# A change to a kernel

A Trainium2 kernel in raw Bass. Each change is traced through the code before it is run; then its result is given, and at the end why.

## The inputs

From the reference program:

~~~python
D_MODEL = 1024
BATCH = 1
SEQ = 512
DEPTH = 2
DEC_BATCH = 1
DEC_SEQ = 64
PAST_LEN = 256
CHUNK = 64
N_A = DEPTH // 2
N_B = DEPTH - N_A
POOL_WINDOWS = (2, 4, 8, 16)
POOL_GROUPS = len(POOL_WINDOWS)
POOL_WIDTH = D_MODEL // 2
POOL_GROUP_DIM = POOL_WIDTH // POOL_GROUPS
POOL_HIST = max(POOL_WINDOWS) - 1
FOX_HEAD_DIM = 64
FOX_WIDTH = D_MODEL // 2
FOX_HEADS = FOX_WIDTH // FOX_HEAD_DIM
MEM_TOKENS = 256
MEM_HEADS = 4
MEM_WIDTH = D_MODEL // 2
MEM_HEAD_DIM = MEM_WIDTH // MEM_HEADS
MIX_WIDTH = POOL_WIDTH + MEM_WIDTH
D_FF = ((8 * D_MODEL // 3 + 255) // 256) * 256
Q_BLOCK = 128
EPS = 1e-6
FORGET_BIAS_INIT = 3.0
FOX_SCALE = FOX_HEAD_DIM ** -0.5
MEM_SCALE = MEM_HEAD_DIM ** -0.5
kernel_name = 'yoco_pool_fox_stream_step'
_drawn_inputs = setup_inputs
def setup_inputs(seed: int = 0) -> dict:
    key = jax.random.key(seed)
    ks = iter(jax.random.split(key, 40))
    D = D_MODEL
    def nrm(shape, scale=1.0):
        return scale * jax.random.normal(next(ks), shape, jnp.float32)
    def gain(shape):
        return 1.0 + nrm(shape, 0.05)
    inp = {}
    inp['x_prompt'] = nrm((BATCH, SEQ, D))
    inp['x_sample'] = nrm((DEC_BATCH, DEC_SEQ, D))
    inp['state_pool'] = nrm((N_A, DEC_BATCH, POOL_HIST, POOL_WIDTH))
    inp['cache_fox_k'] = nrm((DEC_BATCH, PAST_LEN, FOX_HEADS, FOX_HEAD_DIM))
    inp['cache_fox_v'] = nrm((DEC_BATCH, PAST_LEN, FOX_HEADS, FOX_HEAD_DIM))
    inp['cache_fox_logf'] = jax.nn.log_sigmoid(FORGET_BIAS_INIT + nrm((DEC_BATCH, PAST_LEN, FOX_HEADS)))
    inp['cache_mem_k'] = nrm((DEPTH, DEC_BATCH, MEM_TOKENS, MEM_HEADS, MEM_HEAD_DIM))
    inp['cache_mem_v'] = nrm((DEPTH, DEC_BATCH, MEM_TOKENS, MEM_HEADS, MEM_HEAD_DIM))
    inp['mem_prompt'] = nrm((BATCH, MEM_TOKENS, D))
    inp['g_mix'] = gain((DEPTH, D))
    inp['w_in'] = nrm((DEPTH, D, MIX_WIDTH), D ** -0.5)
    inp['w_out'] = nrm((DEPTH, MIX_WIDTH, D), MIX_WIDTH ** -0.5)
    inp['q_norm_mem'] = gain((DEPTH, MEM_HEAD_DIM))
    inp['g_mem'] = gain((DEPTH, D))
    inp['w_mem_kv'] = nrm((DEPTH, D, 2 * MEM_WIDTH), D ** -0.5)
    inp['k_norm_mem'] = gain((DEPTH, MEM_HEAD_DIM))
    inp['w_pool'] = nrm((N_A, POOL_GROUPS, POOL_GROUP_DIM, POOL_GROUP_DIM), POOL_GROUP_DIM ** -0.5)
    inp['pool_scale'] = 1.0 + nrm((N_A, POOL_WIDTH), 0.1)
    inp['q_norm_fox'] = gain((N_B, FOX_HEAD_DIM))
    inp['g_kv'] = gain((D,))
    inp['w_kv'] = nrm((D, 2 * FOX_WIDTH + FOX_HEADS), D ** -0.5)
    inp['k_norm_fox'] = gain((FOX_HEAD_DIM,))
    inp['b_f'] = FORGET_BIAS_INIT + nrm((FOX_HEADS,), 0.1)
    inp['g_ffn'] = gain((DEPTH, D))
    inp['w_gu'] = nrm((DEPTH, D, 2 * D_FF), D ** -0.5)
    inp['w_down'] = nrm((DEPTH, D_FF, D), D_FF ** -0.5)
    return inp
def setup_inputs(seed=0):
    import zlib
    import numpy as np
    out = dict(_drawn_inputs(seed))
    spreads = {}
    factors = {'cache_fox_logf': 7.337, 'q_norm_mem': 8.0, 'q_norm_fox': 7.929}
    for name, (base, spread) in spreads.items():
        noise = np.random.default_rng([zlib.crc32(name.encode()), seed]).standard_normal(out[name].shape)
        drawn = base * np.exp(spread * noise) if base else spread * noise
        out[name] = __import__('jax').numpy.asarray(drawn.astype(out[name].dtype))
    for name, factor in factors.items():
        out[name] = (out[name] * factor).astype(out[name].dtype)
    return out
~~~

## The kernel

This version passes the check below. Parts that the changes do not touch are left out, as marked.

~~~python
from contextlib import ExitStack
import numpy as np
import concourse.bass as bass
from concourse import mybir
F32 = mybir.dt.float32
F32R = mybir.dt.float32r
BF16 = mybir.dt.bfloat16
ACT = mybir.ActivationFunctionType
ALU = mybir.AluOpType
AX = mybir.AxisListType
P = 128
EPS = 1e-6
WINDOWS = (2, 4, 8, 16)
NEG = -1.0e38
RAW_SLOTS = 4
SPLIT_SLOTS = 2
def at(base, per=0, i=0):
    if isinstance(i, int) or per == 0:
        return base + (per * i if per else 0)
    return i * per + base
class Step:
    def __init__(self, kind=None, p=None, g=None, view=None, ncol=None, moving=None, evac=None, c=None,
# ... lines 23 to 26 left out
        self.kind = kind
# ... lines 28 to 38 left out
        self.buf = buf
        self.width = width
# ... lines 41 to 43 left out
        self.block = block
# ... lines 45 to 66 left out
        self.last = last
# ... lines 68 to 70 left out
def encoder_kernel(nc, ins, outs):
    x_prompt, x_sample = ins["x_prompt"], ins["x_sample"]
    D = x_prompt.shape[2]
    L = x_prompt.shape[1]
    LS = x_sample.shape[1]
    T = L + LS
    KC = D // P
    DEPTH = ins["w_in"].shape[0]
    FF = ins["w_down"].shape[1]
    FC = FF // P
    MT_TOK = ins["mem_prompt"].shape[1]
    MK = MT_TOK // P
    HIST = ins["state_pool"].shape[2]
    PAST = ins["cache_fox_k"].shape[1]
    PK = PAST // P
    FH = ins["cache_fox_k"].shape[2]
    FD = ins["cache_fox_k"].shape[3]
    W2 = D // 2
    HC = W2 // P
    HALF = T // 2
    TT = L // P
    NT = TT + 1
    assert L % P == 0 and LS == 64 and DEPTH == 2 and HC == 4 and FD == 64 and FC % 2 == 0
    assert TT == 4 and MK == 2 and PK == 2 and HALF <= 512
    SUB = [(FC + 3 - s) // 4 for s in range(4)]
    SUB0 = [sum(SUB[:s]) for s in range(4)]
    assert sum(SUB) == FC and max(SUB) <= KC
    steps = []
    count = {"panel": 0, "acc": 0, "job": 0, "sq": 0, "xs": 0, "ys": 0, "unit": 0, "normed": 0, "store": 0,
             "zero": 0, "win": 0, "r": 0, "h": 0, "rm": 0, "msq": 0, "pool": 0, "bank": 0}
    panel_shape = []
    units_before, sq_of_norm, branch_bank = {}, {}, {}
    def take(what, n=1):
        count[what] += n
        if what == "job":
            for m in range(count["job"] - n, count["job"]):
                units_before[m] = count["unit"]
        return count[what] - n
    def add(kind, **f):
        s = Step(kind=kind, **f)
        steps.append(s)
        return s
    def panel(view, nk, ncol=P):
        p = take("panel")
        panel_shape.append((nk, ncol))
        return p
    def group(view, ncol, moving, evac, **f):
        p = panel(view, KC, ncol)
        g = take("acc")
        add("group", p=p, g=g, view=view, ncol=ncol, moving=moving, **f)
        add("evac", p=p, g=g, evac=evac, **f)
        return g
    def square(buf, c, g, width):
        return add("square", s=take("sq"), buf=buf, c=c, g=g, width=width).s
    def norm(s, buf, c, gain, width, block):
        n = add("norm", s=s, m=take("job"), n=take("normed"), buf=buf, c=c, gain=gain,
                width=width, block=block, layer=layer).n
        sq_of_norm[n] = s
        return n
    def turn(name, **f):
        return add("turn", name=name, m=take("job"), **f).m
    def store(name, **f):
        return add("store", name=name, o=take("store"), **f).o
    def resid(layer, which, nsub, pbase):
        f = dict(units=count["unit"], layer=layer, which=which, nsub=nsub, p=pbase, g=take("acc", KC), o=count["store"],
                 final=layer == DEPTH - 1 and which == "down", body=4 if nsub == 1 else 2)
        if f["final"]:
            f.update(m=take("job", KC))
        else:
            f.update(xs=take("xs", KC), s=take("sq", KC), z=take("zero"), rjob=rjob[0])
        add("resid", **f)
    rjob = [0]
    marks = {}
    def colsof(w, n0, n1):
        return lambda: w[:, :, n0:n1]
# ... lines 146 to 153 left out
        def chunk(kind, tiles, c, pairs):
            bank = take("bank")
            for n, pair in enumerate(pairs):
                units = []
                for h, t in pair:
                    keys = MT_TOK if kind == "mem" else (P * (t + 1) if t < TT else PAST + LS)
                    per = 1 if kind == "mem" else 2
                    units.append(Step(kind="unit", att=kind, u=take("unit"), h=h, t=t, c=h // per, e=h % per, per=per,
                                      nq=P if t < TT else LS, nk=keys, layer=layer, j=bank))
                twos.append(Step(kind="two", rows=units, first=not twos, last=n == len(pairs) - 1, layer=layer,
                                 j=bank, c=c, t=tiles, att=kind))
            return bank
        for kind, heads in branches:
# ... lines 167 to 175 left out
        before = dict(jobs=count["job"], s=count["sq"], g=count["acc"])
# ... lines 177 to 197 left out
        def spread(n):
            for _ in range(min(n, len(fill))):
                fill.pop(0)()
        def normed_head(kind, c, g, width, then=None):
            def squares(turn_):
                s = square(kind, c, g, width)
                norms.append(lambda: norm(s, kind, c, kind, width, kind in ("fq", "fk")))
                if then is not None:
                    thens.append(then)
            return squares
# ... lines 208 to 234 left out
        def mem_split(c):
            return lambda: add("mem_split", layer=layer, c=c, s=take("msq"), jobs=marks["memt", layer])
# ... lines 237 to 250 left out
                    def windows(turn_):
                        pn = take("pool")
                        add("windows", c=c, n=pn, g=count["acc"], o=take("win", c + 4))
                        def product_(turn_):
                            add("pool", c=c, m=take("job"), y=take("ys"), n=pn)
                        pend.append((turn_ + 1, product_, "pool"))
# ... lines 257 to 276 left out
            def make(c=c, kind=kind):
                g = group(colsof(w_mem[layer], c * P, (c + 1) * P), P, "m", kind, c=c % HC,
                          first=c == 0, xs=layer * KC, layer=layer)
                if kind == "mk":
                    pend.append((now + 1, normed_head("mk", c, g, MT_TOK,
                                                      lambda n_: lambda turn_: turn("mk", c=c, n=n_, layer=layer)), "sq"))
                else:
                    pend.append((now + 1, lambda turn_: turn("mv", c=c % HC, g=g, layer=layer), "turn"))
# ... lines 285 to 304 left out
                    def stored(n_):
                        def turned(turn_):
                            m = turn("fk", c=c, n=n_)
                            store("fk", c=c, m=m)
                        return turned
# ... lines 310 to 314 left out
                        def gates(turn_):
                            turn("gate", g=g)
                            add("log_sigmoid", m=count["job"])
                            store("logf")
                            turn("cfk")
                            turn("cmk", layer=layer)
                            pend.append((turn_ + 2, lambda t_: add("cumsum", m=take("job")), "cumsum"))
# ... lines 322 to 347 left out
    NPANEL = count["panel"]
    GATE_STEPS = 8
    F_STEPS = 7
    DVE_CONSTS = 6 + sum(w - 1 for w in WINDOWS)
    base = 16640
    ctx = ExitStack()
    with ctx:
        def place(name, shape, dt, offset):
            return nc.alloc_sbuf_tensor_at(name, shape, dt, offset=offset)
        XB = KC * T * 4
# ... lines 358 to 365 left out
        X = place("X", [P, KC, T], F32, o_x)
        XH = place("XH", [P, KC, T], F32R, o_xh)
        XL = place("XL", [P, KC, T], F32R, o_xh + XB)
        HH = place("HH", [P, FC, T], F32R, o_hh)
        HL = place("HL", [P, FC, T], F32R, o_hl)
        RAW = place("RAW", [P, RAW_SLOTS, KC, P], F32, o_raw)
        WH = place("WH", [P, SPLIT_SLOTS, KC, P], F32R, o_wh)
        WL = place("WL", [P, SPLIT_SLOTS, KC, P], F32R, o_wl)
        top = [o_e]
        def small(name, shape, dt):
            size = 2 if dt == BF16 else 4
            for n in shape[1:]:
                size *= n
            size = (size + 31) // 32 * 32
            t = place(name, shape, dt, top[0])
            top[0] += size
            assert top[0] <= 229344, name
            return t
        R = small("R", [P, T], F32)
        RM = small("RM", [P, MT_TOK], F32)
        SQ = small("SQ", [P, 2, T], F32)
        ACC = small("ACC", [P, T], F32)
        TG = small("TG", [P, T], F32)
        TU = small("TU", [P, T], F32)
        TGU = [TG, TU]
        MSQ = [slice(0, MT_TOK), slice(MT_TOK, 2 * MT_TOK)]
        IDENT = small("IDENT", [P, P], F32)
        ONES = small("ONES", [P, P], F32)
        BLK = small("BLK", [P, P], F32)
        IDB = small("IDB", [P, P], BF16)
        MASK = small("MASK", [P, P], BF16)
        NVEC = 8 * 7 + 4 + HC + 2
        VROW = small("VROW", [NVEC, P], F32)
        VEC = small("VEC", [P, NVEC], F32)
        GQ = small("GQ", [P, 4], F32)
        BF = small("BF", [FH, 1], F32)
        EPSC = small("EPSC", [P, 2], F32)
        INVC = small("INVC", [P, HC, 16], F32)
        STAT = small("STAT", [P, 3, 4], F32)
        FP = small("FP", [96, L + PAST + LS], BF16)
        NFP = small("NFP", [96, L + PAST + LS], BF16)
        CL = small("CL", [P, PK, FH], F32)
        G_MIX, G_FFN, G_KV, G_MEM = 0, 16, 32, 40
        QN_M, KN_M, PSC, QN_F, KN_F = 56, 58, 60, 64, 65
        a0 = o_hh + XB
        b0 = o_hl + XB
        c0 = o_xh
        MB = KC * MT_TOK * 4
        MH = place("MH", [P, KC, MT_TOK], F32R, a0)
        ML = place("ML", [P, KC, MT_TOK], F32R, b0)
        MTR = place("MTR", [P, KC, MT_TOK], F32, a0 + MB)
        MRAW = place("MRAW", [P, MK, D], F32, b0 + MB)
        UW = HIST + L + HIST + LS
        U = place("U", [P, HC, UW], F32, a0 + 2 * MB)
        FQ = place("FQ", [P, HC, T], F32, a0 + 2 * MB)
        o_l3 = a0 + 2 * MB + HC * UW * 4
        L3 = place("L3", [P, NT + PK, 96], F32, o_l3)
        WP = place("WP", [P, HC, P], F32, o_l3)
        TRI = place("TRI", [P, L], F32, o_l3 + (NT + PK) * 96 * 4)
        assert o_l3 + (NT + PK) * 96 * 4 + L * 4 <= o_hl
        ZQ = place("ZQ", [P, HC, T], F32, b0 + 2 * MB)
        o_cfv = b0 + 2 * MB + HC * T * 4
        CFV = place("CFV", [P, PK, W2], F32, o_cfv)
        HRAW = place("HRAW", [HIST, W2], F32, o_cfv)
        SEL = place("SEL", [96, FH, P], BF16, o_cfv + PK * W2 * 4)
        assert o_cfv + PK * W2 * 4 + FH * P * 2 <= o_raw
        PR = place("PR", [P, 6, 512], F32, a0)
        FT = place("FT", [96, L + PAST + LS], F32, a0)
        PT = place("PT", [P, 4, 512], F32, b0)
        STG = [place("STG0", [P, NT, P], F32, b0 + MB + 4096), place("STG1", [P, NT, P], F32, a0 + MB + 4096)]
        CMK = place("CMK", [P, MK, W2], F32, a0 + MB)
        CFK = place("CFK", [P, PK, W2], F32, a0 + MB + 4096)
        PST = place("PST", [HIST, 2, W2], F32, a0 + MB + 4096)
        CMV = place("CMV", [P, MK, W2], F32, b0 + MB)
        XR = place("XR", [P, TT, D], F32, o_hh)
        XRS = place("XRS", [LS, D], F32, o_hl)
        FK = place("FK", [P, HC, T], F32, c0)
        PW = place("PW", [P, 2, UW], F32, o_hl + XB // 2)
        o_vt = c0 + HC * T * 4
        VT = place("VT", [P, NT, W2], F32, o_vt)
        MKTOK = place("MKTOK", [P, MK, W2], F32, o_vt)
        PD = place("PD", [P, 2, T], F32, o_hh + XB // 2)
        o_c1 = o_vt + NT * W2 * 4
        CFKT = place("CFKT", [P, HC, PAST], F32, o_c1)
        MKT = place("MKT", [P, HC, MT_TOK], F32, o_c1 + 4096)
        MV = place("MV", [P, MK, W2], F32, o_c1 + 8192)
        CMKT = place("CMKT", [P, HC, MT_TOK], F32, o_c1 + 12288)
        YST = [place(f"YST{k}", [P, NT, P], F32, c0 + k * NT * P * 4) for k in range(2)]
        assert o_c1 + 16384 <= o_hh
        LG = small("LG", [P, 6, NT, FH], F32)
        ACCP = ctx.enter_context(nc.psum_tensor("ACCP", [P, 2, 2, 512], F32))
        MISC = ctx.enter_context(nc.psum_tensor("MISC", [P, 2, 2, 512], F32))
        def sem(name):
            return ctx.enter_context(nc.semaphore(name))
        raw_loaded = [sem(f"raw_loaded{i}") for i in range(RAW_SLOTS)]
        hi_ready, lo_ready = sem("hi_ready"), sem("lo_ready")
        panel_used, acc_free = sem("panel_used"), sem("acc_free")
        misc_done, misc_free = sem("misc_done"), sem("misc_free")
        sq_ready, sq_free = sem("sq_ready"), sem("sq_free")
        msq_ready, msq_free = sem("msq_ready"), sem("msq_free")
        half_taken = sem("half_taken")
        xh_ready, xl_ready = sem("xh_ready"), sem("xl_ready")
        yh_ready, yl_ready = sem("yh_ready"), sem("yl_ready")
        mh_ready, ml_ready = sem("mh_ready"), sem("ml_ready")
        r_ready, rm_ready = sem("r_ready"), sem("rm_ready")
        ln_done = sem("ln_done")
# ... lines 472 to 484 left out
        consts, consts_dve = sem("consts"), sem("consts_dve")
# ... lines 486 to 493 left out
        block = ctx.enter_context(nc.Block())
        def halves(w):
            return [(0, w)] if w <= 512 and w != T else [(0, HALF), (HALF, T)]
        def moving_of(kind):
            return {"x": (XH, XL, xl_ready, T), "y": (HH, HL, yl_ready, T),
                    "m": (MH, ML, ml_ready, MT_TOK)}[kind]
        def scores_bank(r):
            return MISC[0:r.nq, (r.u // 2) % 2, r.u % 2]
        def turned_bank(r, g):
            return ACCP[:, g % 2, r.u % 2]
        def values_bank(j, layer):
            return ACCP[:, (attend_g[layer] + 1) % 2, j % 2]
        attend_g = {s.two.layer: s.g for s in steps if s.kind == "scores"}
        BUF = {"q": ZQ, "fq": FQ, "mk": MKT, "fk": FK}
        def r_scale(act, a, m, r):
            for k, (lo, hi) in enumerate(halves(T)):
                a.activation(R[:, lo:hi], MISC[:, m % 2, k, 0:hi - lo], ACT.Ln, bias=EPSC[:, 0:1], scale=1.0 / D)\
                    .then_inc(misc_free if k else ln_done, 1)
            act.wait_ge(misc_free, m + 1)
            a.activation(R[:], R[:], ACT.Exp, scale=-0.5).then_inc(r_ready, 1)
# ... lines 514 to 564 left out
        def pool(s, dve, v):
            dve.wait_ge(yh_ready, s.y + 1)
            dve.wait_ge(misc_free, s.m + 1)
            v.tensor_tensor(HL[:, s.c], PD[:, s.n % 2], HH[:, s.c], ALU.subtract).then_inc(yl_pooled, 1)
        def scale_probs(two, dve, v):
            u, nq = two.rows[0].u, two.rows[0].nq
            dve.wait_ge(probs_ready, u + 2)
            v.reciprocal(STAT[0:nq, 2, u % 4:u % 4 + 2], STAT[0:nq, 1, u % 4:u % 4 + 2]).then_inc(recip_ready, 1)
            dve.wait_ge(recip_ready, u // 2 + 1)
            for r in two.rows:
                pr = PR[0:nq, r.u % 6, 0:r.nk]
                v.tensor_scalar(pr, pr, STAT[0:nq, 2, r.u % 4:r.u % 4 + 1], None, ALU.mult).then_inc(probs_normed, 1)
        VECTORS = [(G_MIX, G_MIX + 16, ins["g_mix"].rearrange("l (k p) -> (l k) p", p=P)),
# ... lines 578 to 583 left out
        def _(sp):
            def load(p, src, per=0, i=0):
                nk, ncol = panel_shape[p]
                src = src if not callable(src) else src()
                if p >= RAW_SLOTS:
                    sp.wait_ge(lo_ready, at(p - RAW_SLOTS + 1, per, i))
                sp.dma_start(RAW[:, p % RAW_SLOTS, 0:nk, 0:ncol], src).then_inc(raw_loaded[p % RAW_SLOTS], 16)
            for tt in range(TT):
                sp.dma_start(XR[:, tt], x_prompt[0, tt * P:(tt + 1) * P]).then_inc(xin_loaded[tt], 16)
                if tt == 0:
                    sp.dma_start(XRS[:], x_sample[0]).then_inc(xin_loaded[TT], 16)
            for n0, n1, src in VECTORS[4:]:
                sp.dma_start(VROW[n0:n1], src).then_inc(vec_loaded, 16)
            for e in range(2):
                sp.dma_start(VROW[QN_F:QN_F + 1, e * FD:(e + 1) * FD], ins["q_norm_fox"]).then_inc(vec_loaded, 16)
                sp.dma_start(VROW[KN_F:KN_F + 1, e * FD:(e + 1) * FD], ins["k_norm_fox"].rearrange("(a d) -> a d", a=1)).then_inc(vec_loaded, 16)
            load(0, next(s for s in steps if s.p == 0 and s.kind == "group").view)
            sp.wait_ge(xin_loaded[TT - 1], 16)
            for s in steps:
                if s.kind == "group":
                    if s.p:
                        load(s.p, s.view)
                elif s.kind == "resid" and s.which == "out":
                    with sp.Fori(0, KC // 4) as i:
                        cols = [sp.snap(i * (4 * P) + k * P) for k in range(4)]
                        for k in range(4):
                            load(s.p + k, w_out[s.layer][:, :, bass.ds(cols[k], P)], 4, i)
                elif s.kind == "resid":
                    with sp.Fori(0, KC) as i:
                        col = sp.snap(i * P)
                        for k in range(4):
                            load(s.p + k, w_down[s.layer][:, SUB0[k]:SUB0[k] + SUB[k], bass.ds(col, P)], 4, i)
                    if s.final:
                        sp.wait_ge(misc_free, s.m + KC)
                        sp.dma_start(outs["y_prompt"][0].rearrange("(t p) d -> p t d", p=P)[:, :, D - P:D],
                                     YST[1][:, 0:TT]).then_inc(y_last_stored, 16)
                elif s.kind == "up":
                    with sp.Fori(0, FC // 2) as i:
                        cols = [sp.snap(i * (2 * P) + (k // 2) * P + (k % 2) * FF) for k in range(4)]
                        for k in range(4):
                            load(s.p + k, w_gu[s.layer][:, :, bass.ds(cols[k], P)], 4, i)
# ... lines 625 to 641 left out
            def out(dst, src, stored):
                gp.dma_start(dst, src).then_inc(stored, 16)
# ... lines 644 to 708 left out
        def _(act):
# ... lines 710 to 712 left out
            def split_hi(q, per=0, i=0):
                if q >= NPANEL:
                    return
                nk, ncol = panel_shape[q]
                act.wait_ge(raw_loaded[q % RAW_SLOTS], at(16 * (q // RAW_SLOTS + 1), 4 * per, i))
                if q >= SPLIT_SLOTS:
                    act.wait_ge(panel_used, at(q - SPLIT_SLOTS + 1, per, i))
                a.activation(WH[:, q % SPLIT_SLOTS, 0:nk, 0:ncol], RAW[:, q % RAW_SLOTS, 0:nk, 0:ncol],
                             ACT.Copy).then_inc(hi_ready, 1)
            a.preload_act_table_set("natural_log_exp_and_others")
            for s in steps:
# ... lines 724 to 727 left out
                elif s.kind == "turn":
# ... lines 729 to 742 left out
                    elif s.name == "hist":
                        src = ps[:, 0, 0:HC * 16].rearrange("p (k t) -> p k t", t=16)[:, :, 0:HIST]
                        a.activation(U[:, :, HIST + L:2 * HIST + L], src, ACT.Copy).then_inc(misc_free, 1)
                    elif s.name == "mk":
                        a.activation(MKTOK[:, :, s.c * P:(s.c + 1) * P],
                                     ps[:, 0, 0:MT_TOK].rearrange("p (t c) -> p t c", c=P), ACT.Copy).then_inc(misc_free, 1)
                    elif s.name == "mv":
                        a.activation(MV[:, :, s.c * P:(s.c + 1) * P],
                                     ps[:, 0, 0:MT_TOK].rearrange("p (t c) -> p t c", c=P), ACT.Copy).then_inc(misc_free, 1)
                    elif s.name in ("cmk", "cfk"):
                        dst = CMKT if s.name == "cmk" else CFKT
# ... lines 754 to 767 left out
                    elif s.name == "gate":
                        act.wait_ge(consts_dve, DVE_CONSTS)
                        a.activation(LG[:, 1, 0:TT], ps[:, 0, 0:TT * FH].rearrange("p (t h) -> p t h", h=FH), ACT.Copy).then_inc(ln_done, 1)
                        a.activation(LG[0:LS, 1, TT], ps[0:LS, 0, TT * FH:NT * FH], ACT.Copy).then_inc(misc_free, 1)
                elif s.kind == "square":
# ... lines 773 to 775 left out
                    else:
                        act.wait_ge(misc_free, NT + 1)
                        src = X[:, s.c]
                    if s.s >= 2:
                        act.wait_ge(sq_free, s.s - 1)
                    a.activation(SQ[:, s.s % 2, 0:s.width], src, ACT.Square).then_inc(sq_ready, 1)
                elif s.kind == "split_x0":
                    act.wait_ge(misc_free, NT + 1)
                    a.activation(XH[:, s.c], X[:, s.c], ACT.Copy, scale=VEC[:, G_MIX + s.c:G_MIX + s.c + 1]).then_inc(xh_ready, 1)
                elif s.kind == "split_kv":
                    a.activation(HH[:, s.c], X[:, s.c], ACT.Copy, scale=VEC[:, G_KV + s.c:G_KV + s.c + 1]).then_inc(yh_ready, 1)
                elif s.kind == "mem_split":
                    act.wait_ge(misc_free, s.jobs)
                    if s.s >= 2:
                        act.wait_ge(msq_free, s.s - 1)
                    a.activation(TU[:, MSQ[s.s % 2]], MTR[:, s.c], ACT.Square).then_inc(msq_ready, 1)
                    v = G_MEM + KC * s.layer + s.c
                    a.activation(MH[:, s.c], MTR[:, s.c], ACT.Copy, scale=VEC[:, v:v + 1]).then_inc(mh_ready, 1)
                elif s.kind in ("r", "rm"):
                    act.wait_ge(misc_done, s.m + 1)
                    if s.kind == "r":
                        r_scale(act, a, s.m, s.r)
                    else:
                        a.activation(RM[:], MISC[:, s.m % 2, 0, 0:MT_TOK], ACT.Ln, bias=EPSC[:, 0:1], scale=1.0 / D).then_inc(misc_free, 1)
                        act.wait_ge(misc_free, s.m + 1)
                        a.activation(RM[:], RM[:], ACT.Exp, scale=-0.5).then_inc(rm_ready, 1)
                elif s.kind == "norm":
                    act.wait_ge(misc_done, s.m + 1)
                    n = FD if s.block else P
                    hv = halves(s.width)
# ... lines 806 to 808 left out
                    act.wait_ge(misc_free, s.m + 1)
                    a.activation(SQ[:, s.s % 2, 0:s.width], SQ[:, s.s % 2, 0:s.width], ACT.Exp, scale=-0.5).then_inc(inv_ready, 1)
                elif s.kind == "pool":
                    act.wait_ge(misc_done, s.m + 1)
                    scale = VEC[:, PSC + s.c:PSC + s.c + 1]
                    for k, (lo, hi) in enumerate(halves(T)):
                        a.activation(HH[:, s.c, lo:hi], MISC[:, s.m % 2, k, 0:hi - lo], ACT.Copy, scale=scale).then_inc(yh_ready if k else ln_done, 1)
                    for k, (lo, hi) in enumerate(halves(T)):
                        a.activation(PD[:, s.n % 2, lo:hi], MISC[:, s.m % 2, k, 0:hi - lo], ACT.Copy, scale=scale).then_inc(misc_free if k else ln_done, 1)
                elif s.kind == "log_sigmoid":
                    act.wait_ge(gate_steps, 1)
# ... lines 820 to 865 left out
                    def take_y(k, turn_, i, s=s):
                        act.wait_ge(misc_done, at(s.m + turn_ + 1, s.body, i))
                        if turn_ >= 0:
                            if not isinstance(i, int) or i or turn_ > 1:
                                act.wait_ge(y_stored[k], at(32 * (turn_ // 2), 32, i))
                        elif not isinstance(i, int) or i > 1:
                            act.wait_ge(y_stored[k], at(-32, 32, i))
                        ps = MISC[:, (s.m + turn_) % 2]
                        a.activation(YST[k][:, 0:TT], ps[:, 0].rearrange("p (t c) -> p t c", c=P), ACT.Copy).then_inc(ln_done, 1)
                        a.activation(YST[k][0:LS, TT], ps[0:LS, 1, 0:P], ACT.Copy).then_inc(misc_free, 1)
# ... lines 876 to 904 left out
                elif s.kind == "up":
                    def up_body(i, first, last, s=s):
                        for k in range(4):
                            if last:
                                split_hi(s.p + 4 * i + k + 2)
                            else:
                                split_hi(s.p + k + 2, 4, i)
                            if first and k == 0:
                                act.wait_ge(misc_done, s.m + 1)
                                r_scale(act, a, s.m, s.r)
                                a.preload_act_table_set("silu_and_others")
                            j = i * 2 + k // 2
                            if k % 2 == 0:
                                act.wait_ge(acc_free, at(s.g + k + 1, 4, i))
                                a.activation(TG[:], TG[:], ACT.Silu).then_inc(silu_done, 1)
                            else:
                                act.wait_ge(h_ready, at(s.j + k // 2 + 1, 2, i))
                                a.activation(HH[:, j], TU[:], ACT.Copy).then_inc(hh_ready, 1)
                    up_body(0, True, False)
                    with act.Fori(1, FC // 2 - 1) as i:
                        up_body(i, False, False)
                    up_body(FC // 2 - 1, False, True)
                    a.preload_act_table_set("natural_log_exp_and_others")
        @block.vector
        def _(dve):
            v = nc.vector
            v.memset(ONES[:], 1.0).then_inc(consts_dve, 1)
            v.memset(BLK[:], 0.0).then_inc(consts_dve, 1)
            v.memset(EPSC[:], EPS).then_inc(consts_dve, 1)
            v.memset(LG[:], 0.0).then_inc(consts_dve, 1)
            dve.wait_ge(consts_dve, 2)
            v.memset(BLK[0:FD, 0:FD], 1.0).then_inc(consts_dve, 1)
            v.memset(BLK[FD:P, FD:P], 1.0).then_inc(consts_dve, 1)
            for gi, w in enumerate(WINDOWS):
                for t in range(w - 1):
                    v.memset(INVC[:, gi, t:t + 1], 1.0 / (t + 1)).then_inc(consts_dve, 1)
            v.memset(U[:, :, 0:HIST], 0.0).then_inc(pads_ready, 1)
            def split_lo(q, per=0, i=0):
                if q >= NPANEL:
                    return
                nk, ncol = panel_shape[q]
                dve.wait_ge(hi_ready, at(q + 1, per, i))
                v.tensor_tensor(WL[:, q % SPLIT_SLOTS, 0:nk, 0:ncol], RAW[:, q % RAW_SLOTS, 0:nk, 0:ncol],
                                WH[:, q % SPLIT_SLOTS, 0:nk, 0:ncol], ALU.subtract).then_inc(lo_ready, 1)
            def split_lo_x(dst, x, gain, hi):
                return v.scalar_tensor_tensor(dst, x, gain, hi, ALU.mult, ALU.subtract)
            def sum_squares(q, width, first, acc, per=0, i=0):
                dve.wait_ge(sq_ready, at(q + 1, per, i))
                if first:
                    return v.tensor_copy(acc, SQ[:, q % 2, 0:width]).then_inc(sq_free, 1)
                dve.wait_ge(sq_free, at(q, per, i))
                return v.tensor_tensor(acc, acc, SQ[:, q % 2, 0:width], ALU.add).then_inc(sq_free, 1)
            for s in steps:
                if s.kind == "first_panel":
                    split_lo(s.p)
                elif s.kind == "group":
                    split_lo(s.p + 2)
                elif s.kind == "square" and s.g is None:
                    sum_squares(s.s, T, s.c == 0, ACC[:])
                elif s.kind == "split_x0":
                    dve.wait_ge(xh_ready, s.xs + 1)
                    split_lo_x(XL[:, s.c], X[:, s.c], VEC[:, G_MIX + s.c:G_MIX + s.c + 1], XH[:, s.c]).then_inc(xl_ready, 1)
                elif s.kind == "split_kv":
                    dve.wait_ge(yh_ready, s.ys + 1)
                    split_lo_x(HL[:, s.c], X[:, s.c], VEC[:, G_KV + s.c:G_KV + s.c + 1], HH[:, s.c]).then_inc(yl_ready, 1)
                elif s.kind == "mem_split":
                    dve.wait_ge(msq_ready, s.s + 1)
                    if s.c == 0:
                        v.tensor_copy(TG[:, 0:MT_TOK], TU[:, MSQ[s.s % 2]]).then_inc(msq_free, 1)
                    else:
                        dve.wait_ge(msq_free, s.s)
                        v.tensor_tensor(TG[:, 0:MT_TOK], TG[:, 0:MT_TOK], TU[:, MSQ[s.s % 2]], ALU.add).then_inc(msq_free, 1)
                    dve.wait_ge(mh_ready, KC * s.layer + s.c + 1)
                    vv = G_MEM + KC * s.layer + s.c
                    split_lo_x(ML[:, s.c], MTR[:, s.c], VEC[:, vv:vv + 1], MH[:, s.c]).then_inc(ml_ready, 1)
                elif s.kind == "norm":
# ... lines 981 to 984 left out
                    if s.n == 0:
                        dve.wait_ge(gate_act, 2)
                    v.scalar_tensor_tensor(b, b, gain, SQ[:, s.s % 2, 0:s.width], ALU.mult, ALU.mult).then_inc(sq_free, 1)
                elif s.kind == "evac":
                    evac(s, dve, v)
# ... lines 990 to 993 left out
                elif s.kind == "log_sigmoid":
# ... lines 995 to 997 left out
                    dve.wait_ge(gate_act, 3)
                    v.tensor_scalar(LG[:, 4], LG[:, 3], 1.0, None, ALU.add).then_inc(gate_steps, 1)
                    dve.wait_ge(gate_steps, 2)
                    v.scalar_tensor_tensor(LG[:, 3], LG[:, 4], -1.0, LG[:, 3], ALU.add, ALU.subtract).then_inc(gate_steps, 1)
                    v.reciprocal(LG[:, 2], LG[:, 4]).then_inc(gate_steps, 1)
                    dve.wait_ge(gate_steps, 4)
# ... lines 1004 to 1018 left out
                    def link(ins):
                        n[0] += 1
                        ins.then_inc(f_steps, 1)
                        dve.wait_ge(f_steps, n[0])
# ... lines 1023 to 1081 left out
                elif s.kind == "up":
                    def up_body(i, first, last, s=s):
                        for k in range(4):
                            if last:
                                split_lo(s.p + 4 * i + k + 2)
                            else:
                                split_lo(s.p + k + 2, 4, i)
                            if first and k == 0:
                                dve.wait_ge(r_ready, s.r + 1)
                            j = i * 2 + k // 2
                            dve.wait_ge(panel_used, at(s.p + k + 1, 4, i))
                            dst = TG if k % 2 == 0 else TU
                            for hf, (lo, hi) in enumerate(halves(T)):
                                v.tensor_tensor(dst[:, lo:hi], ACCP[:, (s.g + k) % 2, hf, 0:hi - lo], R[:, lo:hi],
                                                ALU.mult).then_inc(acc_free if hf else half_taken, 1)
                            if k % 2:
                                dve.wait_ge(acc_free, at(s.g + k + 1, 4, i))
                                dve.wait_ge(silu_done, at(s.j + k // 2 + 1, 2, i))
                                v.tensor_tensor(TU[:], TG[:], TU[:], ALU.mult).then_inc(h_ready, 1)
                                dve.wait_ge(hh_ready, at(s.j + k // 2 + 1, 2, i))
                                v.tensor_tensor(HL[:, j], TU[:], HH[:, j], ALU.subtract).then_inc(hl_ready, 1)
                    up_body(0, True, False)
                    with dve.Fori(1, FC // 2 - 1) as i:
# ... lines 1105 to 1107 left out
        def _(pe):
            t = nc.tensor
            def product(p, g, nk, ncol, hi, lo, width, k0, first, last, per=0, i=0, ready=None, r=None, order=None):
                pe.wait_ge(lo_ready, at(p + 1, per, i))
                q = p % SPLIT_SLOTS
# ... lines 1113 to 1125 left out
            def misc_ready(m, per=0, i=0):
                if m >= 2 or per:
                    pe.wait_ge(misc_free, at(m - 1, per, i))
                if units_before.get(m, 0):
                    pe.wait_ge(probs_ready, units_before[m])
                    pe.wait_ge(pt_ready, units_before[m])
            def turn_blocks(m, blocks):
                for k, (dst, src, n) in enumerate(blocks):
                    last = t.transpose(dst, src, IDENT[0:n, 0:n])
                last.then_inc(misc_done, 1)
            def sums(m, mat, src, width):
                hv = halves(width)
                for k, (lo, hi) in enumerate(hv):
                    last = t.matmul(MISC[:, m % 2, k, 0:hi - lo], mat[:], src[:, lo:hi], start=True, stop=True)
                last.then_inc(misc_done, 1)
            def sum_of_squares(s):
                misc_ready(s.m)
                pe.wait_ge(sq_free, s.s)
                sums(s.m, ONES, ACC, T)
            pe.wait_ge(consts, 6)
            pe.wait_ge(consts_dve, DVE_CONSTS)
            for s in steps:
                if s.kind == "group":
                    hi, lo, sem_, width = moving_of(s.moving)
                    if s.g >= 2:
# ... lines 1151 to 1153 left out
                elif s.kind == "turn":
# ... lines 1155 to 1170 left out
                    elif s.name == "mk":
                        pe.wait_ge(sq_free, sq_of_norm[s.n] + 1)
                        turn_blocks(s.m, [(ps[:, 0, k * P:(k + 1) * P], MKT[:, s.c, k * P:(k + 1) * P], P) for k in range(MK)])
                    elif s.name == "mv":
# ... lines 1175 to 1190 left out
                    elif s.name in ("fk", "fv"):
                        if s.name == "fk":
                            pe.wait_ge(sq_free, sq_of_norm[s.n] + 1)
                            src = FK[:, s.c]
                        else:
# ... lines 1196 to 1202 left out
                                    + [(ps[0:LS, 0, TT * FH:NT * FH], TG[0:FH, L:T], FH)])
                elif s.kind == "r" and s.layer:
                    sum_of_squares(s)
                elif s.kind == "rm":
                    misc_ready(s.m)
                    pe.wait_ge(ml_ready, KC * (s.r + 1))
                    sums(s.m, ONES, TG, MT_TOK)
                elif s.kind == "norm":
                    misc_ready(s.m)
                    pe.wait_ge(sq_ready, s.s + 1)
                    sums(s.m, BLK if s.block else ONES, SQ[:, s.s % 2], s.width)
                elif s.kind == "pool":
                    pe.wait_ge(pooled_in, s.n + 1)
                    pe.wait_ge(wp_loaded, 16)
                    misc_ready(s.m)
                    sums(s.m, WP[:, s.c], PD[:, s.n % 2], T)
                elif s.kind == "cumsum":
# ... lines 1220 to 1225 left out
                    for k in range(PK):
                        t.matmul(MISC[0:96, s.m % 2, 1, k * P:n], L3[:, NT + k], TRI[:, 0:n - k * P], start=k == 0, stop=False)
                    t.matmul(MISC[0:96, s.m % 2, 1, PAST:n], L3[0:LS, TT], TRI[0:LS, 0:LS], start=False, stop=True).then_inc(misc_done, 1)
                elif s.kind == "scores":
                    two = s.two
# ... lines 1231 to 1237 left out
                    if two.att == "mem":
                        for r in two.rows:
                            kt = MKT if r.t < TT else CMKT
                            t.matmul(scores_bank(r)[:, 0:r.nk], ZQ[:, r.h, r.t * P:r.t * P + r.nq], kt[:, r.h],
                                     start=True, stop=True).then_inc(scores_ready, 1)
                    else:
                        for part in range(2 if two.t == TT else 1):
# ... lines 1245 to 1254 left out
                        for r in two.rows:
                            S = scores_bank(r)
# ... lines 1257 to 1276 left out
                    def tiles_of(r):
                        if r.att == "mem":
                            vt = MV if r.t < TT else CMV
                            return [(vt[:, k, r.h * P:(r.h + 1) * P], P) for k in range(MK)]
                        cols = slice(r.h * FD, (r.h + 1) * FD)
                        if r.t < TT:
                            return [(VT[:, k, cols], P) for k in range(r.t + 1)]
                        return [(CFV[:, k, cols], P) for k in range(PK)] + [(VT[0:LS, TT, cols], LS)]
                    def value(r, k, n_tiles):
                        rows = slice(0, P) if r.att == "mem" else slice(r.e * FD, (r.e + 1) * FD)
                        vk, n = tiles_of(r)[k]
                        c0_ = r.t * P if r.t < TT else r.c * LS
                        return t.matmul(values_bank(two.j, two.layer)[rows, c0_:c0_ + r.nq], vk,
                                        PT[0:n, r.u % 4, k * P:k * P + r.nq], start=k == 0, stop=k == n_tiles - 1)
# ... lines 1291 to 1308 left out
                    def y_turn(k, turn_, i, s=s):
                        m = s.m + turn_
                        misc_ready(m, s.body, i)
                        pe.wait_ge(acc_free, at(s.g + turn_ + 1, s.body, i))
                        ps = MISC[:, m % 2]
                        turn_blocks(m, [(ps[:, 0, b * P:(b + 1) * P], TGU[k][:, b * P:(b + 1) * P], P) for b in range(TT)]
                                    + [(ps[0:LS, 1, 0:P], TGU[k][:, L:T], P)])
# ... lines 1316 to 1335 left out
                elif s.kind == "up":
                    def up_body(i, first, s=s):
                        for k in range(4):
                            pe.wait_ge(acc_free, at(s.g + k - 1, 4, i))
                            product(s.p + k, s.g + k, KC, P, XH, XL, T, 0, True, True, 4, i,
                                    [(xl_ready, s.xs + c + 1) for c in range(KC)] if first and k == 0 else None)
                            if first and k == 0:
                                misc_ready(s.m)
                                pe.wait_ge(sq_free, s.s)
                                sums(s.m, ONES, ACC, T)
                    up_body(0, True)
                    with pe.Fori(1, FC // 2) as i:
                        up_body(i, False)
_INS = ["x_prompt", "x_sample", "state_pool", "cache_fox_k", "cache_fox_v", "cache_fox_logf", "cache_mem_k",
        "cache_mem_v", "mem_prompt", "g_mix", "w_in", "w_out", "q_norm_mem", "g_mem", "w_mem_kv", "k_norm_mem",
        "w_pool", "pool_scale", "q_norm_fox", "g_kv", "w_kv", "k_norm_fox", "b_f", "g_ffn", "w_gu", "w_down"]
def kernel(**inputs):
    import concourse.bacc as bacc
    from concourse.bass_utils import run_bass_kernel_spmd
    B, L, D = inputs["x_prompt"].shape
    DB, LS, _ = inputs["x_sample"].shape
    NA, _, HIST, PW = inputs["state_pool"].shape
    _, _, FH, FD = inputs["cache_fox_k"].shape
    DEPTH, _, M, MHEADS, MD = inputs["cache_mem_k"].shape
# ... lines 1360 to 1368 left out
    for name in _INS:
        a = np.ascontiguousarray(inputs[name])
        arrays[f"in_{name}"] = a
        ins[name] = nc.dram_tensor(f"in_{name}", a.shape, mybir.dt.from_np(a.dtype), kind="ExternalInput").ap()
    outs = {name: nc.dram_tensor(f"out_{name}", shape, F32, kind="ExternalOutput").ap() for name, shape in shapes.items()}
# ... lines 1374 to 1377 left out
~~~

## The check

Each version is built for the chip and then run in the instruction-level simulator with its race detector on. The run must end, and the outputs must be finite and agree with the reference within bounds. A version can fail by a data race, a semaphore race, a deadlock, NaN or inf, wrong values, a read of memory that it has not written, or a refusal by the build. The simulator fills memory that was never written with NaN and refuses most reads of bytes that still belong to an earlier tile. The race detector takes semaphore waits and drains, with what follows from them, as order. Queue order serves between TensorE's matmuls and transposes, except in the row-tile case below; on another engine it does not order a compute instruction's write after an earlier compute instruction's read, whatever the distance. It also counts as data races, when nothing orders them, two engines on one PSUM bank and 32-partition quadrant, reads included; two matmuls from different row tiles of one tiling mode into one bank and quadrant; and two Pool instructions in which different Q7 cores both read or both write the same 16 partitions, the cores being counted from each operand's start partition. A wait on an engine's compute instruction covers its earlier compute instructions. Most reads of SBUF or PSUM bytes last written under another tensor's name are refused, padding included.

## Change 1, to the kernel above

~~~diff
--- before.py
+++ after.py
@@ -97,9 +97,9 @@
     assert sum(SUB) == FC and max(SUB) <= KC
     steps = []
     count = {"panel": 0, "acc": 0, "job": 0, "sq": 0, "xs": 0, "ys": 0, "unit": 0, "normed": 0, "store": 0,
-             "zero": 0, "win": 0, "r": 0, "h": 0, "rm": 0, "msq": 0, "pool": 0, "bank": 0}
+             "zero": 0, "win": 0, "r": 0, "h": 0, "rm": 0, "msq": 0, "pool": 0, "bank": 0, "split_sq": 0}
     panel_shape = []
-    units_before, sq_of_norm, branch_bank = {}, {}, {}
+    units_before, sq_of_norm, job_of_norm, branch_bank = {}, {}, {}, {}
     def take(what, n=1):
         count[what] += n
         if what == "job":
@@ -121,11 +121,12 @@
         add("evac", p=p, g=g, evac=evac, **f)
         return g
     def square(buf, c, g, width):
-        return add("square", s=take("sq"), buf=buf, c=c, g=g, width=width).s
+        return add("square", s=take("sq"), n=None if g is None else take("split_sq"), buf=buf, c=c, g=g, width=width).s
     def norm(s, buf, c, gain, width, block):
         n = add("norm", s=s, m=take("job"), n=take("normed"), buf=buf, c=c, gain=gain,
                 width=width, block=block, layer=layer).n
         sq_of_norm[n] = s
+        job_of_norm[n] = count["job"] - 1
         return n
     def turn(name, **f):
         return add("turn", name=name, m=take("job"), **f).m
@@ -383,15 +384,18 @@
             return t
         R = small("R", [P, T], F32)
         RM = small("RM", [P, MT_TOK], F32)
+        SQL = place("SQL", [P, 2, T], F32R, top[0])
         SQ = small("SQ", [P, 2, T], F32)
+        SQH = small("SQH", [P, T], F32R)
         ACC = small("ACC", [P, T], F32)
         TG = small("TG", [P, T], F32)
         TU = small("TU", [P, T], F32)
         TGU = [TG, TU]
         MSQ = [slice(0, MT_TOK), slice(MT_TOK, 2 * MT_TOK)]
         IDENT = small("IDENT", [P, P], F32)
+        ONESR = place("ONESR", [P, P], F32R, top[0])
         ONES = small("ONES", [P, P], F32)
-        BLK = small("BLK", [P, P], F32)
+        BLK = small("BLK", [P, P], F32R)
         IDB = small("IDB", [P, P], BF16)
         MASK = small("MASK", [P, P], BF16)
         NVEC = 8 * 7 + 4 + HC + 2
@@ -402,7 +406,6 @@
         EPSC = small("EPSC", [P, 2], F32)
         INVC = small("INVC", [P, HC, 16], F32)
         STAT = small("STAT", [P, 3, 4], F32)
-        FP = small("FP", [96, L + PAST + LS], BF16)
         NFP = small("NFP", [96, L + PAST + LS], BF16)
         CL = small("CL", [P, PK, FH], F32)
         G_MIX, G_FFN, G_KV, G_MEM = 0, 16, 32, 40
@@ -421,6 +424,7 @@
         o_l3 = a0 + 2 * MB + HC * UW * 4
         L3 = place("L3", [P, NT + PK, 96], F32, o_l3)
         WP = place("WP", [P, HC, P], F32, o_l3)
+        FP = place("FP", [96, L + PAST + LS], BF16, o_l3)
         TRI = place("TRI", [P, L], F32, o_l3 + (NT + PK) * 96 * 4)
         assert o_l3 + (NT + PK) * 96 * 4 + L * 4 <= o_hl
         ZQ = place("ZQ", [P, HC, T], F32, b0 + 2 * MB)
@@ -462,6 +466,7 @@
         panel_used, acc_free = sem("panel_used"), sem("acc_free")
         misc_done, misc_free = sem("misc_done"), sem("misc_free")
         sq_ready, sq_free = sem("sq_ready"), sem("sq_free")
+        sqh_ready, sql_ready = sem("sqh_ready"), sem("sql_ready")
         msq_ready, msq_free = sem("msq_ready"), sem("msq_free")
         half_taken = sem("half_taken")
         xh_ready, xl_ready = sem("xh_ready"), sem("xl_ready")
@@ -779,6 +784,10 @@
                     if s.s >= 2:
                         act.wait_ge(sq_free, s.s - 1)
                     a.activation(SQ[:, s.s % 2, 0:s.width], src, ACT.Square).then_inc(sq_ready, 1)
+                    if s.g is not None:
+                        if s.n:
+                            act.wait_ge(misc_done, job_of_norm[s.n - 1] + 1)
+                        a.activation(SQH[:, 0:s.width], src, ACT.Square).then_inc(sqh_ready, 1)
                 elif s.kind == "split_x0":
                     act.wait_ge(misc_free, NT + 1)
                     a.activation(XH[:, s.c], X[:, s.c], ACT.Copy, scale=VEC[:, G_MIX + s.c:G_MIX + s.c + 1]).then_inc(xh_ready, 1)
@@ -929,12 +938,12 @@
         def _(dve):
             v = nc.vector
             v.memset(ONES[:], 1.0).then_inc(consts_dve, 1)
-            v.memset(BLK[:], 0.0).then_inc(consts_dve, 1)
+            v.memset(BLK[:].bitcast(F32), 0.0).then_inc(consts_dve, 1)
             v.memset(EPSC[:], EPS).then_inc(consts_dve, 1)
             v.memset(LG[:], 0.0).then_inc(consts_dve, 1)
             dve.wait_ge(consts_dve, 2)
-            v.memset(BLK[0:FD, 0:FD], 1.0).then_inc(consts_dve, 1)
-            v.memset(BLK[FD:P, FD:P], 1.0).then_inc(consts_dve, 1)
+            v.memset(BLK[0:FD, 0:FD].bitcast(F32), 1.0).then_inc(consts_dve, 1)
+            v.memset(BLK[FD:P, FD:P].bitcast(F32), 1.0).then_inc(consts_dve, 1)
             for gi, w in enumerate(WINDOWS):
                 for t in range(w - 1):
                     v.memset(INVC[:, gi, t:t + 1], 1.0 / (t + 1)).then_inc(consts_dve, 1)
@@ -961,6 +970,11 @@
                     split_lo(s.p + 2)
                 elif s.kind == "square" and s.g is None:
                     sum_squares(s.s, T, s.c == 0, ACC[:])
+                elif s.kind == "square":
+                    dve.wait_ge(sq_ready, s.s + 1)
+                    dve.wait_ge(sqh_ready, s.n + 1)
+                    v.tensor_tensor(SQL[:, s.s % 2, 0:s.width], SQ[:, s.s % 2, 0:s.width], SQH[:, 0:s.width],
+                                    ALU.subtract).then_inc(sql_ready, 1)
                 elif s.kind == "split_x0":
                     dve.wait_ge(xh_ready, s.xs + 1)
                     split_lo_x(XL[:, s.c], X[:, s.c], VEC[:, G_MIX + s.c:G_MIX + s.c + 1], XH[:, s.c]).then_inc(xl_ready, 1)
@@ -1209,8 +1223,12 @@
                     sums(s.m, ONES, TG, MT_TOK)
                 elif s.kind == "norm":
                     misc_ready(s.m)
-                    pe.wait_ge(sq_ready, s.s + 1)
-                    sums(s.m, BLK if s.block else ONES, SQ[:, s.s % 2], s.width)
+                    pe.wait_ge(sql_ready, s.n + 1)
+                    mat = BLK if s.block else ONESR
+                    for k, (lo, hi) in enumerate(halves(s.width)):
+                        t.matmul(MISC[:, s.m % 2, k, 0:hi - lo], mat[:], SQH[:, lo:hi], start=True, stop=False)
+                        last = t.matmul(MISC[:, s.m % 2, k, 0:hi - lo], mat[:], SQL[:, s.s % 2, lo:hi], start=False, stop=True)
+                    last.then_inc(misc_done, 1)
                 elif s.kind == "pool":
                     pe.wait_ge(pooled_in, s.n + 1)
                     pe.wait_ge(wp_loaded, 16)
~~~

### Trace

1. Hunks in order.
- Counter `split_sq` and dict `job_of_norm` are added.
- `square` gets `n` = `take("split_sq")` when `g` is not None; `norm` records its job number in `job_of_norm[n]`.
- `SQL` (F32R, [P,2,T]) is placed at `top[0]` just before `SQ`, so on the same bytes. `SQH` (F32R, [P,T]) is new. `ONESR` (F32R) is placed on the bytes of `ONES`. `BLK` becomes F32R.
- `FP` leaves the `small` area and is placed at `o_l3`, over `L3` and `WP`.
- Semaphores `sqh_ready` and `sql_ready` are added.
- ScalarE: a second Square into `SQH`, behind `misc_done >= job_of_norm[s.n-1]+1`.
- VectorE: the `BLK` memsets go through `.bitcast(F32)`; a new subtract `SQL = SQ - SQH` increments `sql_ready`.
- TensorE "norm": waits on `sql_ready`, then two matmuls per half into `MISC[:, m%2, k]`, with `BLK` or `ONESR` stationary and `SQH`, `SQL` moving.

2. Space in `small`. `SQH` adds 576×4 = 2304 B per partition. `FP` removes (512+256+64)×2 = 1664 B. The net growth is 640 B. `o_e` is set in left-out lines, so the total against 229344 cannot be formed. `FP` at `o_l3` takes 1664 B inside the 7×96×4 = 2688 B of `L3`, so it ends before `TRI`.

3. Do the index `n` of a split square and the index `n` of its norm agree? `normed_head.squares` calls `square` and then appends `norm(s, ...)` to `norms`. Each split square has one norm, and both counters run 0, 1, 2, … if `norms` is drained in order. Lines 177 to 234 (`step_group`) are left out. `job_of_norm[s.n-1]` is looked up in the engine pass, after all steps exist, so the key is present whenever norm n−1 exists.

4. Can the new ScalarE wait deadlock? Square n waits for `misc_done >= job(norm n−1)+1`. TensorE's norm n−1 needs `misc_free >= m−1`, meaning jobs up to m−2 are freed by ScalarE, and `sql_ready >= n`, from VectorE's step for square n−1. If norm n−1 precedes square n in `steps`, everything is upstream. If it came after, TensorE could need a `misc_free` that ScalarE issues only after square n. That order lies in left-out lines and is not guessed.

5. Is `SQH`, a single buffer, overwritten too early? Its readers for trip n−1 are the VectorE subtract (increments `sql_ready` to n) and the norm matmuls. TensorE waits `sql_ready >= n` before those matmuls, and the last one increments `misc_done`. The Trainium skill (PSUM — Partial Sum Buffer) states that matmuls start and complete in program order. ScalarE's wait `misc_done >= job+1` therefore covers both readers. For n = 0 there is no earlier reader. The read of `src` is the same operand as the first Square, behind the same waits.

6. The subtract. For n = 0, say s = 8: it waits `sq_ready >= 9` and `sqh_ready >= 1`, reads `SQ[:,0]` and `SQH`, and writes `SQL[:,0]`, the same bytes element for element. Both SBUF inputs start at partition 0. TensorE then reads `SQL[:, s%2, lo:hi]` after `sql_ready >= n+1`; the last writer of those bytes is the subtract under the name `SQL`, which fits. ScalarE's norm waits `misc_done >= m+1` and then works on `SQ` again; its Ln lines 806 to 808 are left out. The Exp and the VectorE multiply that increments `sq_free` are unchanged, and the next square into the slot waits `sq_free >= s−1`.

7. PSUM flags. For width 576 the halves are (0,288) and (288,576), in banks k = 0 and 1; for width 256 there is one bank. In each bank `start=True` comes first and `start=False` follows on the same columns, so the second adds to the first. `misc_ready(s.m)` still precedes both, and `misc_done` rises once per job as before.

8. Semaphores. `sqh_ready` has one incrementer (ScalarE) and `sql_ready` one (VectorE), one step per split square, with waits at n+1. The dropped TensorE wait on `sq_ready` is replaced by the chain `sq_ready` → subtract → `sql_ready`. `consts_dve` still totals 6 + (1+3+7+15) = 32 increments.

9. `BLK`. It is written through `BLK[...].bitcast(F32)`, under its own name, and TensorE waits `consts_dve >= DVE_CONSTS` before reading it. Both matmul operands are F32R. On whether a memset through an F32 view is accepted as producer of an F32R matmul operand, the Trainium skill does not say; a build refusal is possible but not shown by the code. The values 0.0 and 1.0 are exact either way.

10. `ONESR`: who writes these bytes under that name? `place("ONESR", ..., top[0])` is evaluated before `small("ONES")` advances `top`, so the two tensors share 512 B per partition. The only writer printed is `v.memset(ONES[:], 1.0)`, and the diff leaves that line unchanged. `ONESR` is a new name, so any write to it would have to appear in the diff; its only other occurrence is `mat = BLK if s.block else ONESR`. Is that branch reached? `block` is `kind in ("fq", "fk")`. The layer-0 norms are "mk" (`normed_head("mk", c, g, MT_TOK, ...)`) and "q" from `BUF`, both with `block` False. The first norm's first matmul thus reads `ONESR[:]`, bytes last written as `ONES`. The check refuses most reads of bytes last written under another tensor's name. This happens on every schedule, at norm n = 0, before any attention.

11. `FP` over `L3` and `WP`. `WP` is used in layer-0 pooling. `L3` is read by the "cumsum" matmuls, and `FP` serves the fox attention of layer 1. The writers of `FP` (lines 1004 to 1081) and its readers are left out, so whether its write follows the cumsum's reads of `L3` cannot be decided. The cumsum comes after the gate of layer 1, far later than the first norm of layer 0.

12. Weighing. The `SQH` reuse closes on `act.wait_ge(misc_done, job_of_norm[s.n - 1] + 1)`, the `SQL` read closes on `pe.wait_ge(sql_ready, s.n + 1)`, and the PSUM flags and counts hold. Two things would come earlier, at build time: the 640 B growth or a refusal of an F32R operand without an F32R producer. Both are possible, and neither is shown by the printed lines. The `FP` alias is undecided and late, and the step order of step 4 is unseen. The read of `ONESR`, never written under that name, is certain on every schedule. The forecast is that the run stops at the first non-block norm matmul with a refused read of another tensor's bytes.

Verdict before the run: it reads memory that it has not written, or goes out of bounds (chance of passing: 10 in 100).

### Result

The version read memory that it had not written, or went out of bounds.

~~~text
RuntimeError: Attempt to read data for sbuf tensor ONESR_66 (id: 23) accessed memory that's potentially conflicting with
  - ONES_67 (line 357, 
~~~

## Trying a fix

Step 10 found this fault: the message names `ONESR_66` as read and `ONES_67` as the conflicting tensor; its remainder is cut. A repair must read the ones under their written name. An F32R view of `ONES` adds neither bytes nor a writer. `SQL` has its own printed writer.

~~~diff
--- before.py
+++ after.py
@@ -394,5 +394,4 @@
         MSQ = [slice(0, MT_TOK), slice(MT_TOK, 2 * MT_TOK)]
         IDENT = small("IDENT", [P, P], F32)
-        ONESR = place("ONESR", [P, P], F32R, top[0])
         ONES = small("ONES", [P, P], F32)
         BLK = small("BLK", [P, P], F32R)
@@ -1225,8 +1224,8 @@
                     misc_ready(s.m)
                     pe.wait_ge(sql_ready, s.n + 1)
-                    mat = BLK if s.block else ONESR
+                    mat = BLK[:] if s.block else ONES[:].bitcast(F32R)
                     for k, (lo, hi) in enumerate(halves(s.width)):
-                        t.matmul(MISC[:, s.m % 2, k, 0:hi - lo], mat[:], SQH[:, lo:hi], start=True, stop=False)
-                        last = t.matmul(MISC[:, s.m % 2, k, 0:hi - lo], mat[:], SQL[:, s.s % 2, lo:hi], start=False, stop=True)
+                        t.matmul(MISC[:, s.m % 2, k, 0:hi - lo], mat, SQH[:, lo:hi], start=True, stop=False)
+                        last = t.matmul(MISC[:, s.m % 2, k, 0:hi - lo], mat, SQL[:, s.s % 2, lo:hi], start=False, stop=True)
                     last.then_inc(misc_done, 1)
                 elif s.kind == "pool":
~~~

The norm matmuls now read bytes that `v.memset(ONES[:], 1.0)` wrote under the same name, behind the unchanged `consts_dve` wait. The space total and all counts stay. Both operands remain F32R. A refusal of the F32R view of an F32 tensor is possible, though `BLK` is already written through an F32 view. The `FP` alias over `L3` rests on left-out waits and could show a second fault. A pass is likely. Chance of passing: 72 in 100.

The patched version passed the check.

The run confirms that the norm matmuls accept `ONES` through an F32R view and that the check finds no second fault behind the refusal. It does not show results on a chip, where the patched version was not run. The patch only quiets the check: it reads the same bytes, in the same format, behind the same wait. It adds no order and keeps the change whole. The hunks of change 1 were tested together, so none is proven alone.

## Why change 1 failed

The rule is the check's: most reads of SBUF or PSUM bytes last written under another tensor's name are refused. Before the change, `sums(s.m, BLK if s.block else ONES, SQ[:, s.s % 2], s.width)` read the constant under its own name.

Only the checker objects (not run on a chip): `pe.wait_ge(consts_dve, DVE_CONSTS)` orders the read after the memset of 1.0, and the patched matmul reads the same bit pattern as F32R.

The trace in hindsight. Step 10 decided it, by the cause the message names. Its counts and those of steps 2 and 8 (2304, 1664, 640, 2688, 512, 32) recount correctly. Step 3's "Lines 177 to 234 (`step_group`) are left out" is too wide: the gaps are 177 to 197 and 208 to 234, with `spread` and `normed_head` printed between; the name `step_group` stands in no printed line of the kernel. Step 4's list of what norm n−1 needs is not complete: where units come before the job, `misc_ready` also waits on `probs_ready` and `pt_ready`. Step 11's "lines 1004 to 1081" is too wide in the same way: the gaps are 1004 to 1018 and 1023 to 1081, with `link` printed between. Steps 3, 4 and 11, the "s = 8" of step 6 and the "q" norm of step 10 rested on left-out lines or a guess. The run started, so neither space nor the bitcast `BLK` memsets were refused. The patched version keeps the `FP` alias, the step order and the single `SQH`, so the check accepts them.

To carry over. When a change places a second tensor over existing SBUF bytes, check that the last write before each read was made under the name that the read uses. A constant filled once under the old name has no write under the new one; here one tensor with a `.bitcast` view passed.
